# A change to a kernel

A Trainium2 kernel in raw Bass. Each change is traced through the code before it is run; then its result is given, and at the end why.

## The inputs

From the reference program:

~~~python
D_MODEL = 1024
BATCH = 1
SEQ = 512
DEPTH = 1
GRID_W = 64
CTX_LEN = 256
N_HEADS = 8
QK_NOPE_DIM = 64
QK_ROPE_DIM = 32
V_HEAD_DIM = 64
Q_LORA_RANK = 384
KV_LORA_RANK = 256
ROPE_THETA = 10000.0
CONV_DIM = 512
CONV_WIDTH = 3
D_FF = 2816
Q_BLOCK = 128
EPS = 1e-6
ATTN_DIM = N_HEADS * V_HEAD_DIM
KV_END = KV_LORA_RANK
KR_END = KV_END + QK_ROPE_DIM
Q_END = KR_END + Q_LORA_RANK
CX_END = Q_END + CONV_DIM
CB_END = CX_END + CONV_DIM
CC_END = CB_END + CONV_DIM
GA_END = CC_END + D_MODEL
GC_END = GA_END + D_MODEL
IN_COLS = GC_END
kernel_name = 'hybrid_mla_shortconv_convffn_dit_block'
_drawn_inputs = setup_inputs
def setup_inputs(seed: int = 0) -> dict:
    key = jax.random.key(seed)
    ks = jax.random.split(key, 24)
    L, D = DEPTH, D_MODEL
    def nrm(k, shape, fan_in, gain=1.0):
        return jax.random.normal(k, shape, jnp.float32) * (gain * fan_in ** -0.5)
    def norm_gain(k, shape):
        return 1.0 + 0.05 * jax.random.normal(k, shape, jnp.float32)
    def bias(k, shape):
        return 0.02 * jax.random.normal(k, shape, jnp.float32)
    return {
        'x': jax.random.normal(ks[0], (BATCH, SEQ, D), jnp.float32),
        'c': jax.random.normal(ks[1], (BATCH, D), jnp.float32),
        'ctx': jax.random.normal(ks[2], (BATCH, CTX_LEN, D), jnp.float32),
        'c_ctx': jax.random.normal(ks[3], (D,), jnp.float32),
        'w_ada': nrm(ks[4], (L, D, 6 * D), D, 0.5),
        'b_ada': bias(ks[5], (L, 6 * D)),
        'norm1_g': norm_gain(ks[6], (L, D)),
        'w_in': nrm(ks[7], (L, D, IN_COLS), D),
        'q_norm_g': norm_gain(ks[8], (L, Q_LORA_RANK)),
        'kv_norm_g': norm_gain(ks[9], (L, KV_LORA_RANK)),
        'w_uq': nrm(ks[10], (L, Q_LORA_RANK, N_HEADS * (QK_NOPE_DIM + QK_ROPE_DIM)), Q_LORA_RANK),
        'w_ukv': nrm(ks[11], (L, KV_LORA_RANK, N_HEADS * (QK_NOPE_DIM + V_HEAD_DIM)), KV_LORA_RANK),
        'conv_w': nrm(ks[12], (L, CONV_WIDTH, CONV_DIM), CONV_WIDTH),
        'conv_b': bias(ks[13], (L, CONV_DIM)),
        'w_attn_out': nrm(ks[14], (L, ATTN_DIM, D), ATTN_DIM),
        'w_conv_out': nrm(ks[15], (L, CONV_DIM, D), CONV_DIM),
        'w_o': nrm(ks[16], (L, D, D), D),
        'norm2_g': norm_gain(ks[17], (L, D)),
        'w_up': nrm(ks[18], (L, D, 2 * D_FF), D),
        'ffn_conv_w': nrm(ks[19], (L, CONV_WIDTH, 2 * D_FF), CONV_WIDTH),
        'ffn_conv_b': bias(ks[20], (L, 2 * D_FF)),
        'w_down': nrm(ks[21], (L, D_FF, D), D_FF),
        'final_g': norm_gain(ks[22], (D,)),
    }
def setup_inputs(seed=0):
    import zlib
    import numpy as np
    out = dict(_drawn_inputs(seed))
    spreads = {}
    factors = {'ctx': 8.0,
     'c_ctx': 4.159,
     'norm1_g': 3.045,
     'q_norm_g': 8.0,
     'kv_norm_g': 8.0,
     'w_uq': 4.16,
     'conv_b': 26.147,
     'norm2_g': 3.579,
     'ffn_conv_b': 8.0}
    for name, (base, spread) in spreads.items():
        noise = np.random.default_rng([zlib.crc32(name.encode()), seed]).standard_normal(out[name].shape)
        drawn = base * np.exp(spread * noise) if base else spread * noise
        out[name] = __import__('jax').numpy.asarray(drawn.astype(out[name].dtype))
    for name, factor in factors.items():
        out[name] = (out[name] * factor).astype(out[name].dtype)
    return out
~~~

## The kernel

This version passes the check below. Parts that the changes do not touch are left out, as marked.

~~~python
from contextlib import ExitStack
import numpy as np
import concourse.bass as bass
from concourse import mybir
F32 = mybir.dt.float32
F32R = mybir.dt.float32r
ACT = mybir.ActivationFunctionType
ALU = mybir.AluOpType
AX = mybir.AxisListType
P = 128
D = 1024
T = 512
# ... lines 13 to 16 left out
NOPE, ROPE, VDIM = 64, 32, 64
# ... lines 18 to 30 left out
DT = D // P
QT, KVT, CT, FT = QR // P, KVR // P, CONV // P, FF // P
TT, CTT, KT = T // P, C // P, K // P
SCALE = float(QK) ** -0.5
HALVES = ((0, T // 2), (T // 2, T))
SLOTS = 4
UNIT = 1024
# ... lines 38 to 42 left out
R_CW = R_CB + CT
R_END0 = R_CW + 3 * CT
R_FW = P
R_FB = R_FW + 6 * FT
# ... lines 47 to 55 left out
U_MERGE = U_CONV + 3 * CT
U_O = U_MERGE + 3 * DT
U_UP = U_O + DT
# ... lines 59 to 61 left out
def build(nc, x, c, ctx, c_ctx, w_ada, b_ada, norm1_g, w_in, q_norm_g, kv_norm_g, w_uq, w_ukv, conv_w,
# ... lines 63 to 65 left out
    with stack:
        def sem(name):
            return stack.enter_context(nc.semaphore(name))
        def sb(name, shape, dt=F32, scope=stack):
            return scope.enter_context(nc.sbuf_tensor(name, shape, dt))
        raw = sb("raw", [P, SLOTS, UNIT])
        whi = sb("whi", [P, SLOTS, UNIT], F32R)
        wlo = sb("wlo", [P, SLOTS, UNIT], F32R)
        hhi = sb("hhi", [P, DT, T], F32R)
        hlo = sb("hlo", [P, DT, T], F32R)
        work = sb("work", [P, 6, T])
        tab = sb("tab", [P, T])
        ident = sb("ident", [P, P])
        ones = sb("ones", [P, P])
        eps = sb("eps", [P, 1])
        prm = sb("prm", [P, R_END])
        mod = sb("mod", [P, 6 * DT])
# ... lines 83 to 127 left out
        x2T = sb("x2T", [P, DT, T], scope=x2)
# ... lines 129 to 144 left out
        ps = stack.enter_context(nc.psum_tensor("ps", [P, 8, BANK], F32))
# ... lines 146 to 148 left out
        w_hi, w_lo, w_used = sem("w_hi"), sem("w_lo"), sem("w_used")
        S = {}
        def s(name):
            if name not in S:
                S[name] = sem(name)
            return S[name]
        def wait(e, semaphore, value):
            if not (isinstance(value, int) and value <= 0):
                e.wait_ge(semaphore, value)
# ... lines 158 to 201 left out
        def split_hi(act, u, slot):
            arrived(act, u, slot)
            wait(act, w_used, u - SLOTS + 1)
            rv, hv, _ = views(u, slot)
            for n, (r, h) in enumerate(zip(rv, hv)):
                ins = nc.scalar.activation(h, r, ACT.Copy)
            ins.then_inc(w_hi, 1)
        def split_lo(e, u, slot, engine=None):
# ... lines 210 to 214 left out
        def used(e, u):
            e.wait_ge(w_used, u + 1)
# ... lines 217 to 246 left out
        def tile_of(t, slot, k, n=P):
            return t[:, slot, k * n:(k + 1) * n]
        def mm3(pe, o, l, r, start, stop):
            pe.matmul(o, l[0], r[0], start=start, stop=False)
            pe.matmul(o, l[0], r[1], start=False, stop=False)
            return pe.matmul(o, l[1], r[0], start=False, stop=stop)
        def project(pe, o, slot, hi, lo, kt=DT, k0=0, start=True, stop=True):
            for k in range(kt):
                last = mm3(pe, o, (tile_of(whi, slot, k0 + k), tile_of(wlo, slot, k0 + k)),
# ... lines 256 to 362 left out
        def _(pool):
# ... lines 364 to 389 left out
            def keys_split(h):
                pool.wait_ge(s("k_raw"), h // 2 * 2 + 2)
                wait(pool, s("s_ps"), TT * (h - 1))
                src = kraw[h % 2 * NOPE:(h % 2 + 1) * NOPE, :]
# ... lines 394 to 441 left out
        def _(act):
# ... lines 443 to 456 left out
            for u in range(U_ADA, U_Q):
                split_hi(act, u, u % SLOTS)
                if u % 2 == 1 and u // 2 < KT:
# ... lines 460 to 465 left out
                    nc.scalar.activation(small[:, 8 + t:9 + t], small[:, t:t + 1], ACT.Sqrt, bias=eps[:, 0:1],
                                         scale=1.0 / D).then_inc(s("x_rms"), 1)
# ... lines 468 to 475 left out
            for n in range(2 * DT):
                k, (lo, hi, to, g, m) = n % DT, ((0, T, hhi, 0, mod), (T, K, chi, 1, modc))[n // DT]
                nc.scalar.activation(to[:, k, :], xnT[:, k, lo:hi], ACT.Identity, bias=m[:, k:k + 1],
                                     scale=gain[:, g, k:k + 1]).then_inc(s("h_hi"), 1)
# ... lines 480 to 494 left out
            for m in range(KVT):
                used(act, U_KV + m)
                nc.scalar.activation(sqk[m], wide(4 + 2 * m), ACT.Square).then_inc(s("p_sq"), 1)
                nc.scalar.activation(ckraw[:, m, :], wide(4 + 2 * m), ACT.Copy).then_inc(s("p_raw"), 1)
                split_hi(act, U_UQ + 1 + m, (U_UQ + 1 + m) % SLOTS)
            act.wait_ge(s("kstat_ps"), 1)
            nc.scalar.activation(sqk[1], wide(2), ACT.Sqrt, bias=eps[:, 0:1], scale=1.0 / KVR).then_inc(s("k_rms"), 1)
            nc.scalar.activation(small[:, 31:32], eps[:, 0:1], ACT.Exp).then_inc(s("table"), 1)
            split_hi(act, U_UQ + 3, (U_UQ + 3) % SLOTS)
            for h in range(HEADS):
                query_ready(act, h)
                wait(act, s("q_lo"), h - 1)
# ... lines 507 to 510 left out
                if h in (1, 3):
                    split_hi(act, U_V + h // 2, (U_V + h // 2) % SLOTS)
# ... lines 513 to 517 left out
            for kt in range(KT):
# ... lines 519 to 525 left out
                else:
                    used(act, U_V)
                nc.scalar.activation(vs[:, kt, :, 0:VDIM], ps[:, kt % 4, :].rearrange("p (h n) -> p h n", n=VDIM),
                                     ACT.Copy).then_inc(s("v_hi"), 1)
            def exps(g):
                act.wait_ge(s("nbias"), g + 1)
                wait(act, s("t_ps"), g - 2)
                nc.scalar.activation(probs(g), wide(2 * (g % 2)), ACT.Exp, bias=neg_bias(g), scale=q_scale[:, g % TT:g % TT + 1],
                                     accum_out=exp_sum(g)).then_inc(s("p_exp"), 1)
            def output_part(h):
                r = slice((h % 2) * VDIM, (h % 2 + 1) * VDIM)
                act.wait_ge(s("pv_ps"), 2 * h + 2)
                wait(act, s("o_sum"), h)
# ... lines 539 to 545 left out
            for g in range(HEADS * TT):
# ... lines 547 to 551 left out
                wait(act, s("pv_ps"), g // 2 - 1)
# ... lines 553 to 565 left out
                if g in CONV_SPLITS:
                    n = CONV_SPLITS.index(g)
                    split_hi(act, U_CONV + n, n)
            output_part(HEADS - 1)
            output_hi(HEADS - 1)
            for j in range(CT):
                cx, y = work[:, 3 * (j % 2), :], work[:, 3 * (j % 2) + 2, :]
                used(act, U_CONV + 3 * j)
                wait(act, s("z_lo"), j - 1)
# ... lines 575 to 577 left out
                split_hi(act, U_CONV + 3 * j + 4, (3 * j + 4) % SLOTS)
                act.wait_ge(s("c_prod"), j + 1)
                nc.scalar.activation(y, work[:, 3 * (j % 2) + 1, :], ACT.Identity, bias=prm[:, R_CB + j:R_CB + j + 1],
                                     scale=prm[:, R_CW + CT + j:R_CW + CT + j + 1]).then_inc(s("c_mid"), 1)
                split_hi(act, U_CONV + 3 * j + 5, (3 * j + 5) % SLOTS)
                act.wait_ge(s("c_z"), j + 1)
                nc.scalar.activation(zhi[:, j, :], work[:, 3 * (j % 2), :], ACT.Copy).then_inc(s("z_hi"), 1)
                split_hi(act, U_CONV + 3 * j + 6, (3 * j + 6) % SLOTS)
            def merge_hi(i, first):
                for dd in range(4):
                    d = 4 * i + dd
                    b = 4 * (dd % 2)
                    for n in range(3):
                        m = 3 * dd + n
                        if n < 2:
                            used(act, U_MERGE + 3 * d + n)
# ... lines 594 to 599 left out
                            act.wait_ge(s("m_sum"), d + 1)
                            nc.scalar.activation(at1(mhi, d), work[:, 3 * (dd % 2) + 2, :], ACT.Copy).then_inc(s("m_hi"), 1)
                        split_hi(act, U_MERGE + 12 * i + m + 4, m % SLOTS)
            merge_hi(0, True)
            with act.Fori(1, 2) as i:
                merge_hi(i, False)
            split_hi(act, U_O + 4, 0)
            act.wait_ge(s("rows2_ps"), 4)
            nc.scalar.activation(rows2[:, 0:2 * D], ps[0:1, 4:8, :].rearrange("p b n -> p (b n)"), ACT.Copy).then_inc(s("rows2_act"), 1)
            act.wait_ge(s("rows2_ps"), 8)
# ... lines 610 to 634 stand in the diff
                    for n in range(2):
                        used(act, U_UP + 2 * j + n)
                        if first and jj == 0:
                            act.wait_ge(s("h2_lo"), 2 * DT)
                        if not (first and jj < 2):
                            act.wait_ge(s("f_prod"), j - 1)
                        nc.scalar.activation(work[:, 3 * jj + n, :], ps[:, 2 * jj + n, :], ACT.Identity,
                                             bias=col(prm, R_FB + n * FT + j),
                                             scale=col(prm, R_FW + 2 * FT + n * FT + j)).then_inc(s("up_mid"), 1)
                        split_hi(act, U_UP + 4 * i + 2 * jj + n + 4, 2 * jj + n)
# ... lines 645 to 651 left out
            with act.Fori(0, (FT - 4) // 4) as i:
                for n in range(4):
                    split_hi(act, U_DOWN + 4 + 4 * i + n, n)
            for k in range(4 + (FT - 4) // 4 * 4, FT):
                split_hi(act, U_DOWN + k, k % 4)
            nc.scalar.activation(small[:, 31:32], eps[:, 0:1], ACT.Sqrt).then_inc(s("table"), 1)
            for d in range(DT):
                act.wait_ge(s("x3_sum"), d + 1)
                wait(act, s("x3_ssq"), d - 1)
                nc.scalar.activation(work[:, d % 2, :], x2T[:, d, :], ACT.Square).then_inc(s("x3_sq"), 1)
                nc.scalar.activation(yT[:, d, :], x2T[:, d, :], ACT.Copy, scale=prm[:, R_FG + d:R_FG + d + 1]).then_inc(s("y_t"), 1)
            act.wait_ge(s("x3stat_ps"), 1)
            nc.scalar.activation(small[:, 0:TT], ps[:, 7, 0:TT], ACT.Sqrt, bias=eps[:, 0:1], scale=1.0 / D).then_inc(s("x3_rms"), 1)
            for d in (3, 7):
                act.wait_ge(s("x3_rinv"), 1)
                act.wait_ge(s("y_ps"), d + 1)
                for t in range(TT):
                    nc.scalar.activation(yo[:, t, d * P:(d + 1) * P], ps[:, d, t * P:(t + 1) * P], ACT.Copy,
                                         scale=small[:, 4 + t:5 + t]).then_inc(s("y_act"), 1)
        @block.vector
        def _(dve):
# ... lines 673 to 678 left out
            for u in range(U_ADA, U_Q):
                split_lo(dve, u, u % SLOTS, nc.vector)
                if u % 2 == 1 and u // 2 < KT:
# ... lines 682 to 685 left out
                    nc.vector.tensor_scalar(xt[:, t, :], xt[:, t, :], small[:, 24 + t:25 + t], None, ALU.mult).then_inc(s("x_norm"), 1)
# ... lines 687 to 691 left out
            used(dve, U_Q - 1)
            nc.vector.tensor_copy(rows1[:, D:2 * D], ps[0:4, 2:4, :].rearrange("p b n -> p (b n)")).then_inc(s("rows1_dve"), 1)
# ... lines 694 to 696 left out
            for n, m in enumerate((mod[:, 0:2 * DT], modc[:])):
                nc.vector.tensor_tensor(out=m, in0=cols[:, n, :], in1=prm[:, R_BADA:R_BADA + 2 * DT], op=ALU.add).then_inc(s("mods1"), 1)
            dve.wait_ge(s("mods1"), 2)
            for n, m in enumerate((mod[:, 0:2 * DT], modc[:])):
                nc.vector.tensor_tensor(out=m, in0=cols[:, 2 + n, :], in1=m, op=ALU.add).then_inc(s("mods1"), 1)
            dve.wait_ge(s("mods1"), 4)
            for g, m in ((0, mod), (1, modc)):
                nc.vector.scalar_tensor_tensor(out=gain[:, g, :], in0=m[:, DT:2 * DT], scalar=1.0, in1=prm[:, R_N1:R_N1 + DT],
                                               op0=ALU.add, op1=ALU.mult).then_inc(s("mods1"), 2)
            for n in range(2 * DT):
                k, (lo, hi, dst, src) = n % DT, ((0, T, hlo, hhi), (T, K, clo, chi))[n // DT]
                dve.wait_ge(s("h_t"), n + 1)
                dve.wait_ge(s("h_hi"), n + 1)
                nc.vector.tensor_tensor(out=dst[:, k, :], in0=ht[:, n % 2, lo:hi], in1=src[:, k, :].bitcast(F32),
# ... lines 711 to 713 left out
            for m in range(QT):
                dve.wait_ge(s("cq_hi"), m + 1)
                nc.vector.scalar_tensor_tensor(out=cqlo[:, m, :], in0=ps[:, m, :], scalar=prm[:, R_QG + m:R_QG + m + 1],
                                               in1=cqhi[:, m, :].bitcast(F32), op0=ALU.mult, op1=ALU.subtract).then_inc(s("cq_lo"), 1)
                if m >= 1:
                    dve.wait_ge(s("p_sq"), m + 1)
                    wait(dve, s("q_sum"), m - 1)
                    nc.vector.tensor_tensor(out=work[:, 3, :], in0=work[:, 3, :], in1=work[:, 3 + m, :], op=ALU.add).then_inc(s("q_sum"), 1)
# ... lines 722 to 724 left out
            nc.vector.tensor_scalar(q_scale, q_scale, SCALE, None, ALU.mult).then_inc(s("q_rinv"), 1)
            dve.wait_ge(s("p_sq"), QT + 2)
            nc.vector.tensor_tensor(out=sqk[0], in0=sqk[0], in1=sqk[1], op=ALU.add).then_inc(s("k_ssq"), 1)
            dve.wait_ge(s("k_rms"), 1)
            nc.vector.reciprocal(sqk[0], sqk[1]).then_inc(s("k_rinv"), 1)
            used(dve, U_KR)
            dve.wait_ge(s("tab_loaded"), 16)
            kr, tmp = krot[NOPE:QK, :], krot2[NOPE:QK, :]
            nc.vector.tensor_tensor(out=kr[:, 0:T], in0=ps[NOPE:QK, 0, :], in1=tab[NOPE:QK, :], op=ALU.mult).then_inc(s("kr"), 1)
            nc.vector.tensor_tensor(out=tmp, in0=ps[QK:P, 0, :], in1=tab[QK:P, :], op=ALU.mult).then_inc(s("kr"), 1)
            nc.vector.tensor_copy(kr[:, T:K], ps[NOPE:QK, 1, 0:C]).then_inc(s("kr"), 1)
            dve.wait_ge(s("kr"), 3)
            nc.vector.tensor_tensor(out=kr[:, 0:T], in0=kr[:, 0:T], in1=tmp, op=ALU.add).then_inc(s("kr"), 1)
# ... lines 738 to 751 left out
            for h in range(HEADS):
# ... lines 753 to 759 left out
                wait(dve, s("q_lo"), h - 1)
                nc.vector.tensor_tensor(out=qval(h)[NOPE:QK, :], in0=r1, in1=r2, op=ALU.add).then_inc(s("q_rope"), 1)
                if h < KVT:
                    dve.wait_ge(s("k_rinv"), 1)
                    nc.vector.scalar_tensor_tensor(out=ckraw[:, h, :], in0=ckraw[:, h, :], scalar=prm[:, R_KVG + h:R_KVG + h + 1],
                                                   in1=sqk[0], op0=ALU.mult, op1=ALU.mult).then_inc(s("ck_t"), 1)
# ... lines 766 to 774 left out
            def maxima(g):
                dve.wait_ge(s("s_ps"), g + 1)
                wait(dve, s("p_exp"), g - 3)
                nc.vector.reduce_max(neg_max(g), wide(2 * (g % 2)), AX.X, negate=True).then_inc(s("nmax"), 1)
                dve.wait_ge(s("nmax"), g + 1)
                nc.vector.tensor_tensor(out=neg_bias(g), in0=neg_max(g), in1=q_scale[:, g % TT:g % TT + 1], op=ALU.mult).then_inc(s("nbias"), 1)
            def inverse(h):
                dve.wait_ge(s("p_exp"), TT * (h + 1))
                wait(dve, s("diag"), h)
                nc.vector.reciprocal(inv_sum, exp_sum(TT * h, TT)).then_inc(s("rsum"), 1)
            def output_value(h):
                r = slice((h % 2) * VDIM, (h % 2 + 1) * VDIM)
                dve.wait_ge(s("o_part"), h + 1)
                wait(dve, s("o_lo"), h)
                nc.vector.tensor_tensor(out=work[r, 1, :], in0=ps[0:VDIM, 7, :], in1=work[r, 0, :], op=ALU.add).then_inc(s("o_sum"), 1)
                dve.wait_ge(s("o_sum"), h + 1)
                dve.wait_ge(s("r_ps"), h + 1)
                nc.vector.tensor_tensor(out=work[r, 1, :], in0=ps[r, 6, :], in1=work[r, 1, :], op=ALU.mult).then_inc(s("o_val"), 1)
# ... lines 793 to 812 left out
            def ada2_add(n, k, g):
                gg = g * D
# ... lines 815 to 819 left out
                if isinstance(k, int) and k == 0:
                    nc.vector.tensor_scalar(adacc[:, gg:gg + D], ada2[:, g % 2, :], cv, None, ALU.mult).then_inc(s("ada2_used"), 1)
                else:
                    dve.wait_ge(s("ada2_used"), n - 3)
                    nc.vector.scalar_tensor_tensor(out=adacc[:, gg:gg + D], in0=ada2[:, g % 2, :], scalar=cv,
                                                   in1=adacc[:, gg:gg + D], op0=ALU.mult, op1=ALU.add).then_inc(s("ada2_used"), 1)
            for j in range(CT):
                b = 3 * (j % 2)
                cx, prod, y = (work[:, b + n, :] for n in range(3))
                used(dve, U_CONV + 3 * j + 1)
                dve.wait_ge(s("c_x"), j + 1)
                nc.vector.tensor_tensor(out=prod, in0=ps[:, b + 1, :], in1=cx, op=ALU.mult).then_inc(s("c_prod"), 1)
                dve.wait_ge(s("c_mid"), j + 1)
                nc.vector.scalar_tensor_tensor(out=y[:, 1:T], in0=prod[:, 0:T - 1], scalar=prm[:, R_CW + j:R_CW + j + 1],
                                               in1=y[:, 1:T], op0=ALU.mult, op1=ALU.add).then_inc(s("c_tap"), 1)
                dve.wait_ge(s("c_tap"), 2 * j + 1)
                nc.vector.scalar_tensor_tensor(out=y[:, 0:T - 1], in0=prod[:, 1:T], scalar=prm[:, R_CW + 2 * CT + j:R_CW + 2 * CT + j + 1],
                                               in1=y[:, 0:T - 1], op0=ALU.mult, op1=ALU.add).then_inc(s("c_tap"), 1)
                dve.wait_ge(s("c_tap"), 2 * j + 2)
                used(dve, U_CONV + 3 * j + 2)
                nc.vector.tensor_tensor(out=cx, in0=ps[:, b + 2, :], in1=y, op=ALU.mult).then_inc(s("c_z"), 1)
# ... lines 841 to 845 left out
            def merge_lo(i, first):
                for dd in range(4):
# ... lines 848 to 852 left out
                    for n in range(2):
                        used(dve, U_MERGE + 3 * d + 2)
                        dve.wait_ge(s("g_sig"), 2 * d + n + 1)
                        nc.vector.tensor_tensor(out=work[:, w + n, :], in0=ps[:, b + 2 + n, :], in1=work[:, w + n, :],
                                                op=ALU.mult).then_inc(s("m_prod"), 1)
# ... lines 858 to 860 left out
                    nc.vector.tensor_tensor(out=work[:, w + 2, :], in0=work[:, w, :], in1=work[:, w + 1, :],
                                            op=ALU.add).then_inc(s("m_sum"), 1)
                    dve.wait_ge(s("m_hi"), d + 1)
                    nc.vector.tensor_tensor(out=at1(mlo, d), in0=work[:, w + 2, :], in1=at1(mhi, d).bitcast(F32),
                                            op=ALU.subtract).then_inc(s("m_lo"), 1)
            merge_lo(0, True)
            with dve.Fori(1, 2) as i:
                merge_lo(i, False)
            dve.wait_ge(s("rows2_ps"), 8)
            nc.vector.tensor_copy(rows2[:, 2 * D:4 * D], ps[0:1, 4:8, :].rearrange("p b n -> p (b n)")).then_inc(s("rows2_dve"), 1)
            dve.wait_ge(s("cols2_ps"), 1)
            nc.vector.tensor_tensor(out=mod[:, 2 * DT:6 * DT], in0=ps[:, 7, 0:4 * DT], in1=prm[:, R_BADA + 2 * DT:R_BADA + 6 * DT],
                                    op=ALU.add).then_inc(s("mods2"), 4)
# ... lines 874 to 896 stand in the diff
                nc.vector.reciprocal(work[:, 4, lo:hi], work[:, 3, lo:hi]).then_inc(s("x2_rinv"), 1)
            def h2_t(n, k):
                lo, hi = HALVES[n]
                if k == 0:
                    dve.wait_ge(s("x2_rinv"), n + 1)
                wait(dve, s("h2_lo"), n * DT + k - 1)
                nc.vector.scalar_tensor_tensor(out=work[:, k % 2, lo:hi], in0=x2T[:, k, lo:hi], scalar=gain[:, 2, k:k + 1],
                                               in1=work[:, 4, lo:hi], op0=ALU.mult, op1=ALU.mult).then_inc(s("h2_t"), 1)
            def h2_lo(n, k):
                lo, hi = HALVES[n]
                dve.wait_ge(s("h2_hi"), n * DT + k + 1)
                nc.vector.scalar_tensor_tensor(out=hlo[:, k, lo:hi], in0=work[:, k % 2, lo:hi], scalar=mod[:, 3 * DT + k:3 * DT + k + 1],
                                               in1=hhi[:, k, lo:hi].bitcast(F32), op0=ALU.add, op1=ALU.subtract).then_inc(s("h2_lo"), 1)
            inverse_rms2(0)
            h2_t(0, 0)
            for i in range(2 * DT):
# ... lines 913 to 919 stand in the diff
                    j = 2 * i + jj
                    for n in range(2):
                        u, p = work[:, 3 * jj + n, :], ps[:, 2 * jj + n, :]
                        dve.wait_ge(s("up_mid"), 2 * j + n + 1)
                        nc.vector.scalar_tensor_tensor(out=u[:, 1:T], in0=p[:, 0:T - 1], scalar=col(prm, R_FW + n * FT + j),
                                                       in1=u[:, 1:T], op0=ALU.mult, op1=ALU.add).then_inc(s("up_gate" if n == 0 else "up_val"), 1)
                        dve.wait_ge(s("up_gate" if n == 0 else "up_val"), 2 * j + 1)
                        nc.vector.scalar_tensor_tensor(out=u[:, 0:T - 1], in0=p[:, 1:T], scalar=col(prm, R_FW + 4 * FT + n * FT + j),
                                                       in1=u[:, 0:T - 1], op0=ALU.mult, op1=ALU.add).then_inc(s("up_gate" if n == 0 else "up_val"), 1)
# ... lines 929 to 932 left out
                    nc.vector.tensor_tensor(out=work[:, 3 * jj + 2, :], in0=work[:, 3 * jj, :], in1=work[:, 3 * jj + 1, :],
                                            op=ALU.mult).then_inc(s("f_prod"), 1)
# ... lines 935 to 940 left out
            for d in range(DT):
                dve.wait_ge(s("d_ps"), d + 1)
                nc.vector.scalar_tensor_tensor(out=x2T[:, d, :], in0=ps[:, d, :], scalar=mod[:, 5 * DT + d:5 * DT + d + 1],
                                               in1=x2T[:, d, :], op0=ALU.mult, op1=ALU.add).then_inc(s("x3_sum"), 1)
# ... lines 945 to 951 left out
            for d in (0, 1, 2, 4, 5, 6):
                dve.wait_ge(s("y_ps"), d + 1)
                nc.vector.tensor_tensor(out=yo[:, :, d * P:(d + 1) * P], in0=ps[:, d, :].rearrange("p (t n) -> p t n", n=P),
                                        in1=inv, op=ALU.mult).then_inc(s("y_dve"), 1)
        @block.tensor
        def _(pe):
# ... lines 958 to 963 left out
            for u in range(U_ADA, U_Q):
                k, half = (u - U_ADA) // 2, (u - U_ADA) % 2
                unit(u)
                for b in range(2):
                    for w in (whi, wlo):
                        last = pe.matmul(ps[:, 2 * half + b, :], chl[:, k, :], tile_of(w, u % SLOTS, b, 512),
                                         start=k == 0 and w is whi, stop=k == DT - 1 and w is wlo)
                last.then_inc(w_used, 1)
                t = u // 2
                if u % 2 == 1 and t < KT:
                    pe.wait_ge(s("x_norm"), t + 1)
                    wait(pe, s("xT_dve"), t - 1)
                    wait(pe, s("xT_act"), t - 1)
                    for m in range(DT):
                        last = pe.transpose(ps[:, 4 + 2 * (t % 2) + m // 4, (m % 4) * P:(m % 4 + 1) * P],
                                            xt[:, t, m * P:(m + 1) * P], ident[:])
                    last.then_inc(s("xT_ps"), 1)
# ... lines 981 to 988 left out
            for m in range(2 * DT):
                last = pe.transpose(ps[:, 4, 4 * m:4 * m + 4], rows1[:, m * P:(m + 1) * P], ident[0:4, 0:4])
            last.then_inc(s("cols1_ps"), 1)
# ... lines 992 to 996 left out
            for m in range(QT):
                u = U_Q + m
                unit(u)
                for k in range(DT):
                    if m == 0:
                        pe.wait_ge(s("h_lo"), k + 1)
                    last = mm3(pe, ps[:, m, :], (tile_of(whi, u % SLOTS, k), tile_of(wlo, u % SLOTS, k)),
                               (hhi[:, k, :], hlo[:, k, :]), k == 0, k == DT - 1)
                last.then_inc(w_used, 1)
            for n, u in enumerate((U_KV, U_KV + 1, U_KR)):
# ... lines 1007 to 1010 left out
                if n == 1:
                    pe.wait_ge(s("prm_ffn"), 1)
                    pe.wait_ge(s("q_sum"), QT - 1)
                    for t in range(TT):
                        last = pe.matmul(ps[:, 3, t:t + 1], work[:, 3, t * P:(t + 1) * P], ones[:, 0:1], start=True, stop=True)
                    last.then_inc(s("qstat_ps"), 1)
# ... lines 1017 to 1019 left out
                if n == 2:
                    pe.wait_ge(s("k_ssq"), 1)
                    pe.wait_ge(s("q_rms"), 1)
                    pe.matmul(ps[:, 3, 0:C], ones[:], sqk[0][:, T:K], start=True, stop=True)
                    pe.matmul(ps[:, 2, :], ones[:], sqk[0][:, 0:T], start=True, stop=True).then_inc(s("kstat_ps"), 1)
                project(pe, ps[:, bank, :], u % SLOTS, hhi, hlo).then_inc(w_used, 1)
            pe.wait_ge(s("p_raw"), KVT)
            for h in range(HEADS):
                unit(U_UQ + h // 2)
                wait(pe, s("q_rope"), 3 * (h - 3))
                wait(pe, s("q_nope"), h - 3)
                slot = (U_UQ + h // 2) % SLOTS
                for k in range(QT):
                    w = tuple(t[:, slot, (2 * k + h % 2) * P:(2 * k + h % 2 + 1) * P] for t in (whi, wlo))
                    last = mm3(pe, ps[:, 4 + h % 4, :], w, (cqhi[:, k, :], cqlo[:, k, :]), k == 0, k == QT - 1)
                last.then_inc(s("q_ps") if h % 2 == 0 else w_used, 1)
            def keys(pair, part):
# ... lines 1037 to 1040 left out
                for k in range(KVT):
                    w = tuple(t[:, slot, k * 512 + pair * P:k * 512 + (pair + 1) * P] for t in (whi, wlo))
                    last = mm3(pe, ps[:, 6, 0:hi - lo], w, (ckhi[:, k, lo:hi], cklo[:, k, lo:hi]), k == 0, k == KVT - 1)
                last.then_inc(w_used if (pair, part) == (HEADS // 2 - 1, 1) else s("k_ps"), 1)
# ... lines 1045 to 1048 left out
            def values(kt):
                slot = U_V % SLOTS
                wait(pe, s("v_lo"), kt - 3)
                for k in range(KVT):
                    last = mm3(pe, ps[:, kt % 4, :], (ckhi[:, k, kt * P:(kt + 1) * P], cklo[:, k, kt * P:(kt + 1) * P]),
                               (tile_of(whi, slot, k, 512), tile_of(wlo, slot, k, 512)), k == 0, k == KVT - 1)
                last.then_inc(s("v_ps") if kt < KT - 1 else w_used, 1)
# ... lines 1056 to 1065 left out
            def scores(g):
                h, t = g // TT, g % TT
                wait(pe, s("p_exp"), g - 1)
# ... lines 1069 to 1074 left out
                for bank, lo, hi in ((1, T, K), (0, 0, T)):
                    last = mm3(pe, ps[:, 2 * (g % 2) + bank, 0:hi - lo], q,
                               (khi[0:QK, h % 2, lo:hi], klo[0:QK, h % 2, lo:hi]), True, True)
                last.then_inc(s("s_ps"), 1)
            def transposes(g):
                pe.wait_ge(s("p_exp"), g + 1)
                for half, lo, hi in ((0, 0, 4), (1, 4, KT)):
                    wait(pe, s("pt_lo" if half else "pt_lo0"), g)
                    for kt in range(lo, hi):
                        last = pe.transpose(ps[:, 4 + half, (kt - lo) * P:(kt - lo + 1) * P], probs(g)[:, kt * P:(kt + 1) * P], ident[:])
                    last.then_inc(s("t_ps" if half else "t_ps0"), 1)
            def output(h, half, part):
                pe.wait_ge(s("pt_lo"), TT * h + 2 * half + 2)
                wait(pe, s("o_val"), h)
                q = slice(half * 2 * P, (half + 1) * 2 * P)
                for kt in range(3 * part, 3 * part + 3):
                    for n, p_ in enumerate((pthi, ptlo)):
                        last = pe.matmul(ps[:, 7, q], vs[:, kt, h, :], p_[:, kt, q], start=kt == 0 and n == 0,
                                         stop=kt == KT - 1 and n == 1)
                if part == 1:
                    last.then_inc(s("pv_ps"), 1)
            def row_factors(h):
                pe.wait_ge(s("k_raw"), min(2 * (h // 2) + 4, HEADS))
                pe.wait_ge(s("diag"), h + 1)
                pe.matmul(ps[:, 6, :], ones[:], diag, start=True, stop=True).then_inc(s("r_ps"), 1)
# ... lines 1100 to 1125 left out
            for j in range(CT):
                for n in range(3):
                    u = U_CONV + 3 * j + n
                    unit(u)
                    wait(pe, s("c_z"), j - 1)
                    project(pe, ps[:, 3 * (j % 2) + n, :], u % SLOTS, hhi, hlo).then_inc(w_used, 1)
            def merge(i, first):
                for dd in range(4):
# ... lines 1134 to 1138 left out
                    for n in range(2):
                        m = 3 * dd + n
                        pe.wait_ge(w_lo, U_MERGE + 12 * i + m + 1)
                        project(pe, ps[:, b + n, :], m % SLOTS, hhi, hlo).then_inc(w_used, 1)
# ... lines 1143 to 1146 left out
                        pe.wait_ge(s("z_lo"), CT)
                        pe.wait_ge(s("o_lo"), HEADS)
                    for k in range(CT):
                        mm3(pe, ps[:, b + 2, :], (tile_of(whi, slot, k), tile_of(wlo, slot, k)),
                            (qhi[:, 2 * k, :], qlo[:, 2 * k, :]), k == 0, k == CT - 1)
                    project(pe, ps[:, b + 3, :], slot, zhi, zlo, kt=CT, k0=CT).then_inc(w_used, 1)
            merge(0, True)
            with pe.Fori(1, 2) as i:
                merge(i, False)
# ... lines 1156 to 1161 stand in the diff
                    last = pe.transpose(ps[:, 4 + d % 4, t * P:(t + 1) * P], xtok[:, t, d * P:(d + 1) * P], ident[:])
                last.then_inc(s("xT2_ps"), 1)
            for d in range(DT):
                unit(U_O + d)
                wait(pe, s("x2_sum"), d - 3)
                if d == 0:
                    pe.wait_ge(s("m_lo"), DT - 1)
                    pe.wait_ge(s("m_prod"), 2 * DT - 2)
                    project(pe, ps[:, 0, :], 0, mhi, mlo, kt=DT - 1, stop=False)
                    pe.wait_ge(s("m_lo"), DT)
                    mm3(pe, ps[:, 0, :], (tile_of(whi, 0, DT - 1), tile_of(wlo, 0, DT - 1)), (mhi[:, DT - 1, :], mlo[:, DT - 1, :]),
                        False, True).then_inc(w_used, 1)
                    pe.wait_ge(s("ada2_used"), 4 * DT)
                    mod_rows(0)
# ... lines 1176 to 1184 stand in the diff
                    if d >= 4:
                        residual_in(d)
                    project(pe, ps[:, d % 4, :], d % SLOTS, mhi, mlo).then_inc(w_used, 1)
                if d == 1:
                    pe.wait_ge(s("rows2_act"), 1)
                    mod_rows(4)
                if d == 3:
                    pe.wait_ge(s("xtok_loaded"), 16 * TT)
                    pe.wait_ge(s("rows2_dve"), 1)
                    for m in range(4 * DT):
                        last = pe.transpose(ps[:, 7, m:m + 1], rows2[:, m * P:(m + 1) * P], ident[0:1, 0:1])
                    last.then_inc(s("cols2_ps"), 1)
                    for n in range(3):
# ... lines 1198 to 1206 stand in the diff
                    for n in range(2):
                        m = 2 * jj + n
                        pe.wait_ge(w_lo, U_UP + 4 * i + m + 1)
                        pe.wait_ge(s("up_gate" if n == 0 else "up_val"), 2 * j - 2)
# ... lines 1211 to 1216 stand in the diff
                            unit(U_UP + m)
                        last = mm3(pe, ps[:, m, lo:hi], (tile_of(whi, m, k), tile_of(wlo, m, k)), (hhi[:, k, lo:hi], hlo[:, k, lo:hi]),
                                   k == 0, k == DT - 1)
                        if (n, k) == (1, DT - 1):
                            last.then_inc(w_used, 1)
            unit(U_UP + 3)
            project(pe, ps[:, 3, :], 3, hhi, hlo).then_inc(w_used, 1)
            with pe.Fori(1, FT // 2) as i:
                up(i)
            def down(k, slot, start=False):
                pe.wait_ge(w_lo, U_DOWN + k + 1)
                pe.wait_ge(s("f_lo"), k + 1)
                for n, m in enumerate((4, 5, 6, 7, 0, 1, 2, 3)):
                    if start and n == 4:
                        pe.wait_ge(s("up_val"), 2 * FT)
                    last = mm3(pe, ps[:, m, :], (tile_of(whi, slot, m), tile_of(wlo, slot, m)),
                               (at1(fhi, k), at1(flo, k)), start, False)
                last.then_inc(w_used, 1)
# ... lines 1235 to 1241 left out
            def result(d):
                pe.wait_ge(s("y_t"), d + 1)
                for t in range(TT):
                    last = pe.transpose(ps[:, d, t * P:(t + 1) * P], yT[:, d, t * P:(t + 1) * P], ident[:])
                last.then_inc(s("y_ps"), 1)
            pe.wait_ge(w_lo, U_ALL)
            pe.wait_ge(s("f_lo"), FT)
            for m in range(DT):
                for k in range(FT - 3, FT):
                    last = mm3(pe, ps[:, m, :], (tile_of(whi, k % SLOTS, m), tile_of(wlo, k % SLOTS, m)),
                               (fhi[:, k, :], flo[:, k, :]), False, k == FT - 1)
                last.then_inc(s("d_ps"), 1)
# ... lines 1254 to 1256 left out
            for t in range(TT):
                last = pe.matmul(ps[:, 7, t:t + 1], work[:, 2, t * P:(t + 1) * P], ones[:, 0:1], start=True, stop=True)
            last.then_inc(s("x3stat_ps"), 1)
# ... lines 1260 to 1264 left out
def rope_table():
# ... lines 1266 to 1269 left out
    for a, at in enumerate((t // GRID_W, t % GRID_W)):
# ... lines 1271 to 1275 left out
def kernel(**inputs):
# ... lines 1277 to 1288 left out
    args.append(nc.dram_tensor("out_dram", (T, D), F32, kind="ExternalOutput").ap())
    build(nc, *args)
    r = run_bass_kernel_spmd(nc, [arrays], core_ids=[0])
    return r.results[0]["out_dram"].reshape(1, T, D)
~~~

## The check

Each version is built for the chip and then run in the instruction-level simulator with its race detector on. The run must end, and the outputs must be finite and agree with the reference within bounds. A version can fail by a data race, a semaphore race, a deadlock, NaN or inf, wrong values, a read of memory that it has not written, or a refusal by the build. The simulator fills memory that was never written with NaN and refuses most reads of bytes that still belong to an earlier tile.

## Change 1, to the kernel above

~~~diff
--- before.py
+++ after.py
@@ -610,25 +610,35 @@
             nc.scalar.activation(small[:, 30:31], eps[:, 0:1], ACT.Sqrt).then_inc(s("table"), 1)
             for d in range(1, SLOTS):
                 split_hi(act, U_O + 4 + d, d)
+            def square2(d, lo, hi):
+                act.wait_ge(s("x2_sum"), d + 1 + (lo > 0))
+                nc.scalar.activation(work[:, d % 2, lo:hi], x2T[:, d, lo:hi], ACT.Square).then_inc(s("x2_sq"), 1)
+            def rms2(n):
+                lo, hi = HALVES[n]
+                act.wait_ge(s("x2stat_ps"), n + 1)
+                nc.scalar.activation(work[:, 3, lo:hi], ps[:, 4 + n, 0:hi - lo], ACT.Sqrt, bias=eps[:, 0:1], scale=1.0 / D).then_inc(s("x2_rms"), 1)
             for d in range(DT):
                 act.wait_ge(s("xT2_ps"), d + 1)
                 nc.scalar.activation(x2T[:, d, :], ps[:, 4 + d % 4, :], ACT.Copy).then_inc(s("x2_in"), 1)
                 wait(act, s("x2_ssq"), d - 1)
-                for n, (lo, hi) in enumerate(HALVES if d == DT - 1 else ((0, T),)):
-                    act.wait_ge(s("x2_sum"), d + n + 1)
-                    nc.scalar.activation(work[:, d % 2, lo:hi], x2T[:, d, lo:hi], ACT.Square).then_inc(s("x2_sq"), 1)
+                if d < DT - 1:
+                    square2(d, 0, T)
                 if SLOTS <= d < DT - 1:
                     split_hi(act, U_O + 4 + d, d % SLOTS)
-            for n, (lo, hi) in enumerate(HALVES):
-                act.wait_ge(s("x2stat_ps"), n + 1)
-                nc.scalar.activation(work[:, 3, lo:hi], ps[:, 4 + n, 0:hi - lo], ACT.Sqrt, bias=eps[:, 0:1], scale=1.0 / D).then_inc(s("x2_rms"), 1)
-            for n, (lo, hi) in enumerate(HALVES):
-                for k in range(DT):
-                    act.wait_ge(s("h2_t"), n * DT + k + 1)
-                    nc.scalar.activation(hhi[:, k, lo:hi], work[:, k % 2, lo:hi], ACT.Identity,
-                                         bias=mod[:, 3 * DT + k:3 * DT + k + 1]).then_inc(s("h2_hi"), 1)
-                    if (n, k) == (0, 0):
-                        split_hi(act, U_UP + 3, 3)
+            square2(DT - 1, *HALVES[0])
+            rms2(0)
+            for i in range(2 * DT):
+                n, k = i // DT, i % DT
+                lo, hi = HALVES[n]
+                act.wait_ge(s("h2_t"), i + 1)
+                nc.scalar.activation(hhi[:, k, lo:hi], work[:, k % 2, lo:hi], ACT.Identity,
+                                     bias=mod[:, 3 * DT + k:3 * DT + k + 1]).then_inc(s("h2_hi"), 1)
+                if i == 1:
+                    square2(DT - 1, *HALVES[1])
+                if i == 4:
+                    rms2(1)
+                if i == 5:
+                    split_hi(act, U_UP + 3, 3)
             def up(i, first):
                 for jj in range(2):
                     j = 2 * i + jj
@@ -874,23 +884,29 @@
             dve.wait_ge(s("mods2"), 4)
             nc.vector.scalar_tensor_tensor(out=gain[:, 2, :], in0=mod[:, 4 * DT:5 * DT], scalar=1.0, in1=prm[:, R_N2:R_N2 + DT],
                                            op0=ALU.add, op1=ALU.mult).then_inc(s("mods2"), 1)
+            def residual(d, lo, hi):
+                dve.wait_ge(s("x2_in"), d + 1)
+                if d == DT - 1 and lo == 0:
+                    dve.wait_ge(s("last_half_ps"), 1)
+                else:
+                    used(dve, U_O + d)
+                src = ps[:, 6, 0:hi - lo] if lo > 0 else ps[:, d % 4, lo:hi]
+                nc.vector.scalar_tensor_tensor(out=x2T[:, d, lo:hi], in0=src, scalar=mod[:, 2 * DT + d:2 * DT + d + 1],
+                                               in1=x2T[:, d, lo:hi], op0=ALU.mult, op1=ALU.add).then_inc(s("x2_sum"), 1)
+            def squares_sum(d, lo, hi):
+                dve.wait_ge(s("x2_sq"), d + 1 + (lo > 0))
+                if d == 0:
+                    nc.vector.tensor_copy(work[:, 2, :], work[:, 0, :]).then_inc(s("x2_ssq"), 1)
+                else:
+                    dve.wait_ge(s("x2_ssq"), d)
+                    nc.vector.tensor_tensor(out=work[:, 2, lo:hi], in0=work[:, 2, lo:hi], in1=work[:, d % 2, lo:hi],
+                                            op=ALU.add).then_inc(s("x2_ssq"), 1)
             for d in range(DT):
-                dve.wait_ge(s("x2_in"), d + 1)
-                for n, (lo, hi) in enumerate(HALVES if d == DT - 1 else ((0, T),)):
-                    if d == DT - 1 and n == 0:
-                        dve.wait_ge(s("last_half_ps"), 1)
-                    else:
-                        used(dve, U_O + d)
-                    src = ps[:, 0, 0:hi - lo] if n == 1 else ps[:, d % 4, lo:hi]
-                    nc.vector.scalar_tensor_tensor(out=x2T[:, d, lo:hi], in0=src, scalar=mod[:, 2 * DT + d:2 * DT + d + 1],
-                                                   in1=x2T[:, d, lo:hi], op0=ALU.mult, op1=ALU.add).then_inc(s("x2_sum"), 1)
-                    dve.wait_ge(s("x2_sq"), d + n + 1)
-                    if d == 0:
-                        nc.vector.tensor_copy(work[:, 2, :], work[:, 0, :]).then_inc(s("x2_ssq"), 1)
-                    else:
-                        dve.wait_ge(s("x2_ssq"), d)
-                        nc.vector.tensor_tensor(out=work[:, 2, lo:hi], in0=work[:, 2, lo:hi], in1=work[:, d % 2, lo:hi],
-                                                op=ALU.add).then_inc(s("x2_ssq"), 1)
+                if d < DT - 1:
+                    residual(d, 0, T)
+                    squares_sum(d, 0, T)
+            residual(DT - 1, *HALVES[0])
+            squares_sum(DT - 1, *HALVES[0])
             def inverse_rms2(n):
                 lo, hi = HALVES[n]
                 dve.wait_ge(s("x2_rms"), n + 1)
@@ -913,7 +929,11 @@
                 if i + 1 < 2 * DT:
                     h2_t((i + 1) // DT, (i + 1) % DT)
                 h2_lo(i // DT, i % DT)
-                if i == 4:
+                if i == 0:
+                    residual(DT - 1, *HALVES[1])
+                if i == 1:
+                    squares_sum(DT - 1, *HALVES[1])
+                if i == 5:
                     inverse_rms2(1)
             def up(i, first):
                 for jj in range(2):
@@ -1156,6 +1176,10 @@
             def mod_rows(b0):
                 for b in range(b0, b0 + 4):
                     pe.matmul(ps[0:1, 4 + b % 4, :], ones[:, 0:1], adacc[:, b * 512:(b + 1) * 512], start=True, stop=True).then_inc(s("rows2_ps"), 1)
+            def norm2_stat(n):
+                lo, hi = HALVES[n]
+                pe.wait_ge(s("x2_ssq"), DT + n)
+                pe.matmul(ps[:, 4 + n, 0:hi - lo], ones[:], work[:, 2, lo:hi], start=True, stop=True).then_inc(s("x2stat_ps"), 1)
             def residual_in(d):
                 wait(pe, s("x2_in"), d - 3)
                 for t in range(TT):
@@ -1176,9 +1200,12 @@
                 elif d == DT - 1:
                     residual_in(d)
                     for n, (lo, hi) in enumerate(HALVES):
-                        wait(pe, s("x2_sum"), d - 3 + n)
+                        if n == 1:
+                            pe.wait_ge(s("x2_in"), 7)
                         for k in range(DT):
-                            last = mm3(pe, ps[:, (3, 0)[n], 0:hi - lo], (tile_of(whi, d % SLOTS, k), tile_of(wlo, d % SLOTS, k)),
+                            if (n, k) == (1, DT // 2 + 1):
+                                norm2_stat(0)
+                            last = mm3(pe, ps[:, (3, 6)[n], 0:hi - lo], (tile_of(whi, d % SLOTS, k), tile_of(wlo, d % SLOTS, k)),
                                        (mhi[:, k, lo:hi], mlo[:, k, lo:hi]), k == 0, k == DT - 1)
                         last.then_inc(s("last_half_ps") if n == 0 else w_used, 1)
                 else:
@@ -1198,9 +1225,6 @@
                         residual_in(n)
                     pe.wait_ge(s("mods2"), 4)
                     residual_in(3)
-            for n, (lo, hi) in enumerate(HALVES):
-                pe.wait_ge(s("x2_ssq"), DT + n)
-                pe.matmul(ps[:, 4 + n, 0:hi - lo], ones[:], work[:, 2, lo:hi], start=True, stop=True).then_inc(s("x2stat_ps"), 1)
             def up(i):
                 for jj in range(2):
                     j = 2 * i + jj
@@ -1211,6 +1235,8 @@
                         project(pe, ps[:, m, :], m, hhi, hlo).then_inc(w_used, 1)
             for n, (lo, hi) in enumerate(HALVES):
                 for k in range(DT):
+                    if (n, k) == (0, 2):
+                        norm2_stat(1)
                     pe.wait_ge(s("h2_lo"), n * DT + k + 1)
                     for m in range(3):
                         if k == 0:
~~~

### Trace

1. The hunks in order.
 - ACT: `square2` and `rms2` become helpers. The d = 7 square is split around the h2 loop: half 0 before it, half 1 at i == 1, `rms2(1)` at i == 4. `split_hi(U_UP + 3)` moves from (0,0) to i == 5. Touches work rows 0, 1, 3, banks 4 and 5, `x2_sum`, `x2_sq`, `x2stat_ps`, `x2_rms`.
 - DVE: `residual` and `squares_sum` helpers. The half 1 source becomes bank 6 instead of bank 0. Touches x2T, work row 2, `x2_ssq`.
 - DVE loop: half 1 `residual` at i == 0, `squares_sum` at i == 1, `inverse_rms2(1)` at i == 5.
 - PE: `norm2_stat(n)` writes bank 4 + n.
 - PE d = 7: half 1 goes to bank 6 after `x2_in` ≥ 7, with `norm2_stat(0)` inside that half at k = 5.
 - PE: the old statistics block is removed; `norm2_stat(1)` goes at (0,2) of the first up pass.

2. ACT counts. The d loop does `square2(d, 0, T)` for d = 0..6, so `x2_sq` reaches 7. `square2(7, 0, 256)` waits `x2_sum` ≥ 8 and makes 8; `square2(7, 256, 512)` waits ≥ 9 and makes 9. DVE's `residual` gives 7 for d = 0..6, then 8, then 9. `squares_sum` waits `x2_sq` ≥ 8 and 9 for the halves and gives `x2_ssq` 8 and 9. PE waits `DT + n` = 8 and 9. The counts match, each semaphore having one incrementing engine.

3. Could ACT's half 0 square overwrite work row 1 while DVE still reads the d = 5 square? At d = 7 ACT passes `wait(act, s("x2_ssq"), d - 1)`, which is 6, and the sixth increment is the d = 5 add. Half 1 writes columns 256 to 512 of row 1, whose last reader is that same add; meanwhile h2_t(0,1) uses columns 0 to 256 only. Disjoint, so no conflict.

4. Is bank 6 free when PE starts half 1? Bank 6 is `4 + d % 4` for d = 2 and d = 6. ACT's copy for d = 6 raises `x2_in` to 7, and PE does `pe.wait_ge(s("x2_in"), 7)`. Transposes of d = 7 go to bank 7. The rows2 use of banks 4..7 lies before those transposes and was copied out under `rows2_act` and `rows2_dve`. Can that wait be met? ACT at d = 6 needs `xT2_ps` 7, raised in PE's d = 6 branch before its project. Before that, ACT's d = 5 work needs `x2_sum` 6 and the `U_UP + 1` split needs w_used of U_O + 5, all earlier on PE. It is met.

5. The removed wait `wait(pe, s("x2_sum"), d - 3 + n)` guarded bank 0 for half 1 (value 5). Bank 0 is no longer written there. Bank 3 for half 0 is covered by the loop head's `x2_sum` ≥ 4, the d = 3 read. Nothing is lost at this point.

6. Does `norm2_stat(0)` inside half 1 deadlock? It needs `x2_ssq` 8, from `squares_sum(7, half 0)`, which needs `x2_sq` 8, which needs `residual` half 0, which needs `last_half_ps` 1 and `x2_in` 8. `last_half_ps` is raised at the end of half 0 on PE, already issued, and `residual_in(7)` was issued before half 0. ACT must also clear `split_hi(U_UP + 2)` at d = 6, which waits w_used ≥ U_O + 7, meaning U_O + 6 finished. None needs the second half of unit 7. Closed.

7. Does the nested matmul damage the open group in bank 6? It targets bank 4 with start=True. The Trainium skill's PSUM page says a `first_mm` clears written bits over the bank containing its output only, so bank 6 keeps its sums and k = 5..7 keep adding. Bank 4's prior reader is the d = 4 copy (`x2_in` 5), covered by the wait at 7. The increment is on `x2stat_ps`; `last` is reassigned by mm3 afterwards, so w_used still marks the end of half 1.

8. PE computes half 1 from mhi, mlo and slot 3 while ACT and DVE start writing hhi and hlo. Is anything shared? hhi, hlo, whi and wlo are separate allocations, and merge multiplies by hhi while mhi is being produced, so mhi is not hhi. The last reads of hhi precede `norm2_stat(0)` on PE, and the PE page of the skill says matmuls complete in program order; ACT has seen `x2stat_ps` 1. DVE writes hlo after `x2_rms` 1 and `h2_hi`, which follow it. Closed.

9. DVE and ACT by hand.
 - Before the loop: DVE `inverse_rms2(0)` needs `x2_rms` 1; then h2_t = 1.
 - i = 0: DVE h2_t(0,1) writes work row 1, columns 0..256. Its earlier reader, the half 0 squares add, finished before `x2_rms` 1 (through `x2_ssq` 8). h2_lo(0,0) needs h2_hi 1; ACT gives it. Then `residual` half 1 waits w_used for U_O + 7, gives `x2_sum` 9.
 - i = 1: ACT needs h2_t 2 (issued at DVE i = 0), gives h2_hi 2, then waits `x2_sum` 9. DVE does h2_t(0,2) on h2_lo ≥ 1, h2_lo(0,1) on h2_hi 2, then waits `x2_sq` 9. ACT supplies it with no need of anything later from DVE. `x2_ssq` = 9.
 - i = 4: ACT has h2_t 5, gives h2_hi 5, then waits `x2stat_ps` 2.
 - i = 5: DVE needs h2_hi 6, behind ACT's rms2(1); then `inverse_rms2(1)` on `x2_rms` 2.
 - i = 7: DVE h2_t(1,0) needs `x2_rinv` 2 and h2_lo ≥ 7. Present.
 - i = 15: DVE skips h2_t, finishes h2_lo 16 on h2_hi 16.

10. Does `x2stat_ps` 2 arrive? PE at (0,0) and (0,1) waits h2_lo 1 and 2, made by DVE at i = 0 and 1, plus `unit(U_UP + m)` for m = 0..2. Their high splits were issued by ACT at d = 4, 5, 6. The printed DVE code here has no low splits; the low splitter's lines are left out, but it needs the same units as before. Then `x2_ssq` 9 comes at DVE i = 1. No cycle appears: nothing DVE or ACT does through i = 1 waits for `norm2_stat(1)`.

11. Bank 5: last reader is the d = 5 copy, `x2_in` 6, before PE's wait of 7. PE's open groups are in banks 0, 1, 2, so start=True in bank 5 leaves them. DVE may read bank 6 only before h2_lo 2 anyway, and PE is not in it then.

12. The up pass writes banks 0..2 after h2_lo ≥ 1. Their readers are `residual` for d = 4, 5, 6; those gave `x2_sum` 5..7, and ACT's `x2_sq` 8, waited for by DVE before h2_lo, follows `x2_sum` 8. Ordered, and bank 3 too, since its half 0 reader is that eighth increment.

13. `split_hi(U_UP + 3)` at i == 5 waits w_used ≥ U_UP, unit U_O + 7 done. Is it needed sooner? PE's `unit(U_UP + 3)` comes after both halves of the first up pass, and ACT at i = 5 is not held by it. Closed.

14. Reuse after: ACT's first up writes wait `h2_lo` 2 * DT, covering rows 0, 1, 3, 4. Work row 2 is rewritten by DVE's product after `x2_rms` 2, hence after `norm2_stat(1)` read it. x2T[:, 7, 256:512] is read at h2_t(1,7), after DVE's wait for `x2_sq` 9, which follows its `x2_sum` 9. Operands keep legal engines: ACT and DVE read PSUM, 4-byte data; DVE takes one PSUM input in `residual`.

15. Forecast: no fault found. The riskiest new access is PE's half 1 write into bank 6, closed by `pe.wait_ge(s("x2_in"), 7)`; the riskiest wait is `norm2_stat(1)`, closed by DVE's half 1 add at i == 1. The version is expected to pass.

Verdict before the run: it passes the check (chance of passing: 88 in 100).

### Result

The version passed the check.

## Why change 1 passed

A near version failed with a data race:

~~~text
PsumBankConflict: PSUM bank conflict (core 0): PE WRITE(ps) and the earlier DVE READ(ps) both use PSUM bank 0, partitions 0-31, and nothing orders them: the earlier instruction is DVE instruction #376 and engine PE is only synchronized with DVE instructions through #375.
[cut]
~~~

From that version to this one:

~~~diff
--- before.py
+++ after.py
@@ -891,5 +891,5 @@
                 else:
                     used(dve, U_O + d)
-                src = ps[:, 0, 0:hi - lo] if lo > 0 else ps[:, d % 4, lo:hi]
+                src = ps[:, 6, 0:hi - lo] if lo > 0 else ps[:, d % 4, lo:hi]
                 nc.vector.scalar_tensor_tensor(out=x2T[:, d, lo:hi], in0=src, scalar=mod[:, 2 * DT + d:2 * DT + d + 1],
                                                in1=x2T[:, d, lo:hi], op0=ALU.mult, op1=ALU.add).then_inc(s("x2_sum"), 1)
@@ -1201,9 +1201,10 @@
                     residual_in(d)
                     for n, (lo, hi) in enumerate(HALVES):
-                        wait(pe, s("x2_sum"), d - 3 + n)
+                        if n == 1:
+                            pe.wait_ge(s("x2_in"), 7)
                         for k in range(DT):
                             if (n, k) == (1, DT // 2 + 1):
                                 norm2_stat(0)
-                            last = mm3(pe, ps[:, (3, 0)[n], 0:hi - lo], (tile_of(whi, d % SLOTS, k), tile_of(wlo, d % SLOTS, k)),
+                            last = mm3(pe, ps[:, (3, 6)[n], 0:hi - lo], (tile_of(whi, d % SLOTS, k), tile_of(wlo, d % SLOTS, k)),
                                        (mhi[:, k, lo:hi], mlo[:, k, lo:hi]), k == 0, k == DT - 1)
                         last.then_inc(s("last_half_ps") if n == 0 else w_used, 1)
~~~

The change moves DVE's half 1 `residual` behind `h2_lo(0, 0)`. PE's first up matmul waits, besides its weights, only for `h2_lo` ≥ 1 and, through `ps[:, m, lo:hi]` with m = 0, writes bank 0. A residual that still read bank 0 would come after the very increment that releases PE.

The near version did that with `ps[:, 0, 0:hi - lo]`. Its message says PE is synchronized with DVE through #375 and that the bank 0 read is #376, with nothing ordering it against PE's write. Likely #375 is `h2_lo(0, 0)` and #376 the half 1 residual.

Here `src = ps[:, 6, 0:hi - lo]` and `(3, 6)[n]` move that half to bank 6. The up matmuls before the read stay in banks 0 to 2. Those banks' last readers are the residuals for d = 4, 5, 6, all before `h2_lo` 1 in DVE's order.

Bank 6 was last read by ACT's copy for d = 6, which `pe.wait_ge(s("x2_in"), 7)` covers; d = 7 transposes into bank 7. The deciding rule is in the code, namely which wait releases PE, and in the message. The Trainium skill's PSUM page gives the same danger: a TensorE write and a VectorE read in one bank and quadrant at once raise an error.

The trace in hindsight. The forecast was right. Steps 4, 11 and 12 decided it: bank 6 is free at `x2_in` 7, PE is not in bank 6 while DVE reads it, and banks 0 to 2 have their last readers at `x2_sum` 5 to 7, before `h2_lo` 1. Step 5 stopped at bank 0 no longer being written by half 1; the near run shows why that matters. Step 10 rested partly on the left-out low splitter, and step 8 on the unprinted allocation of mhi; the pass settles both for the simulator. A run on a chip: not run.

To carry over. When a PSUM read is moved later on its engine, past an increment that another engine waits for, check which bank that waiter writes next. If it is the bank of the moved read, the read can go to another bank, as here, or that write must be ordered behind the read.
